# A change to a kernel

A Trainium2 kernel in Tile. Each change is traced through the code before it is run; then its result is given, and at the end why.

## The inputs

From the reference program:

~~~python
D_MODEL = 1024
BATCH = 1
SEQ = 1024
DEPTH = 1
DEC_BATCH = 1
DEC_SEQ = 1024
PAST_LEN = 128
N_MEM = 256
DA_HEADS = 4
DA_DH = D_MODEL // 16
DA_DV = 2 * DA_DH
DA_W = DA_HEADS * DA_DV
CV_W = D_MODEL // 4
CONV_K = 3
MX_HEADS = 4
MX_DH = D_MODEL // 16
MX_W = MX_HEADS * MX_DH
MIX_W = DA_W + CV_W + MX_W
QK_W = 2 * DA_HEADS * DA_DH
SPLITS = (QK_W, QK_W, DA_W, DA_W, CV_W, CV_W, CV_W, CV_W, MX_W, MX_W)
IN_W = sum(SPLITS)
ROPE_THETA = 500000.0
ROT_DIM = DA_DH // 4
Q_BLOCK = 128
ALPHA = (2 * DEPTH) ** 0.25
BETA = (8 * DEPTH) ** -0.25
LN_EPS = 1e-5
kernel_name = "hybrid_diffattn_shortconv_memxattn_encoder"
_first_inputs = setup_inputs
_narrow_inputs = setup_inputs
~~~

The reference program's inputs, by name, type and shape:

~~~text
x_prompt: float32 [1, 1024, 1024]
x_sample: float32 [1, 1024, 1024]
mem_prompt: float32 [1, 256, 1024]
mem_sample: float32 [1, 256, 1024]
in_ln_g: float32 [1024]
in_ln_b: float32 [1024]
w_in: float32 [1, 1024, 3584]
w_mem_kv: float32 [1, 1024, 512]
lam_q1: float32 [1, 64]
lam_k1: float32 [1, 64]
lam_q2: float32 [1, 64]
lam_k2: float32 [1, 64]
subln_g: float32 [1, 128]
conv_w: float32 [1, 3, 256]
w_o: float32 [1, 1024, 1024]
ln_g: float32 [1, 1024]
ln_b: float32 [1, 1024]
~~~

## The kernel

This version passes the check below.

~~~python
import heapq
import math
from contextlib import ExitStack
import numpy as np
import concourse.bass as bass
import concourse.tile as tile
from concourse import mybir
from concourse.masks import make_identity
from concourse._compat import with_exitstack
F32 = mybir.dt.float32
F32R = mybir.dt.float32r
AF = mybir.ActivationFunctionType
ALU = mybir.AluOpType
AX = mybir.AxisListType
PSUM = bass.MemoryType.PSUM
DRAM = bass.MemoryType.DRAM
P = 128
D = 1024
S = 1024
HS = 512
KB = D // P
H = 4
DH = 64
NMEM = 256
ROT = 16
THETA = 500000.0
ALPHA = 2.0 ** 0.25
EPS = 1e-5
LAM_INIT = 0.8 - 0.6 * math.exp(0.0)
QSCALE = DH ** -0.5
Q0, K0, V0, G0 = 0, 512, 1024, 1536
CB, CC, CH, CG = 2048, 2304, 2560, 2816
QM, GM = 3072, 3328
MKV = 3584
X1, X2, X3 = 3000, 4200, 6200
PD = 1000
T0, T1 = 2500, 17000
N0, G1 = 14500, 2000
XL, Y1 = 24000, 3500
P2 = 2000
WS = 2500, 5000
W0, W1 = 2500, 1500
LAG = 2200
FD = 800
RD = 2500
MD = 800
SETS = (("Q", 4), ("K", 4), ("V", 4), ("G", 4), ("CB", 2), ("CC", 2), ("CH", 2), ("CG", 2),
        ("QM", 2), ("GM", 2), ("MK", 2), ("MV", 2))
TILE = {}
for _n, _c in SETS:
    for _j in range(_c):
        TILE[_n, _j] = len(TILE)
NT = len(TILE)
SWAP = list(range(8, 16)) + list(range(8)) + list(range(16, 32))
MEMORDER = (0, 2, 1, 3)
def rope_tables():
    inv = (np.float32(THETA) ** (-np.arange(0, ROT, 2, dtype=np.float32) / np.float32(ROT))).astype(np.float32)
    ang = np.arange(S, dtype=np.float32)[:, None] * inv[None, :]
    cos, sin = np.cos(ang).astype(np.float32).T, np.sin(ang).astype(np.float32).T
    out = np.zeros((P, 2, S), np.float32)
    out[:, 0] = 1.0
    for r in (0, DH):
        out[r:r + 8, 0], out[r + 8:r + 16, 0] = cos, cos
        out[r:r + 8, 1], out[r + 8:r + 16, 1] = -sin, sin
    return out
class Flow:
    def __init__(self):
        self.t, self.n, self.due = 0.0, 0, []
    def pe(self, ns):
        self.t += ns
        while self.due and self.due[0][0] <= self.t:
            heapq.heappop(self.due)[2]()
    def after(self, ns, fn):
        done = []
        def once():
            if not done:
                done.append(True)
                fn()
        self.n += 1
        heapq.heappush(self.due, (self.t + ns, self.n, once))
        return once
    def flush(self):
        while self.due:
            self.t = max(self.t, self.due[0][0])
            heapq.heappop(self.due)[2]()
@with_exitstack
def encoder(ctx, tc, x0, x1, xt0, xt1, memt, wt, wo, cols, lam4, rope, ln_rows, y0, y1):
    nc = tc.nc
    X, XT, Y = (x0, x1), (xt0, xt1), (y0, y1)
    fl = Flow()
    after = fl.after
    ctx.enter_context(tc.manual_schedule())
    pool = ctx.enter_context(tc.tile_pool(name="sb", bufs=1))
    dram = ctx.enter_context(tc.tile_pool(name="dr", bufs=1, space=DRAM))
    psS = ctx.enter_context(tc.tile_pool(name="psS", bufs=2, space=PSUM))
    psF = ctx.enter_context(tc.tile_pool(name="psF", bufs=1, space=PSUM))
    psX = ctx.enter_context(tc.tile_pool(name="psX", bufs=1, space=PSUM))
    psO = ctx.enter_context(tc.tile_pool(name="psO", bufs=1, space=PSUM))
    BUFS = dict(wraw=2, wh=2, wl=2, kh=2, kl=2, qh=3, ql=3, vh=2, vl=2, e0=8, ev=5, gt=2, og=2, r0=4, small=16)
    def sb(shape, dt, tag, name):
        return pool.tile(shape, dt, tag=tag, name=name, bufs=BUFS.get(tag, 1))
    def bank(shape, name):
        return psX.tile(shape, F32, tag="x", name=name)
    dma = nc.sync.dma_start
    V, G, A, T = nc.vector, nc.gpsimd, nc.scalar, nc.tensor
    def hi_of(out, x, scale=1.0):
        G.tensor_scalar(out, x, scale, 1.0, op0=ALU.mult, op1=ALU.mult)
    def lo_of(out, x, hi, eng=None):
        (eng or V).tensor_tensor(out, x, hi.bitcast(F32), op=ALU.subtract)
    def flat(t, offset, ap):
        return bass.AP(tensor=t.tensor, offset=t.offset + offset, ap=ap)
    const = {}
    def constants():
        ident = const["ident"] = pool.tile([P, P], F32, name="ident")
        make_identity(nc, ident)
        ones = const["ones"] = pool.tile([P, 1], F32, name="ones")
        G.memset(ones, 1.0)
        mhalf = const["mhalf"] = pool.tile([P, 8], F32, name="mhalf")
        G.memset(mhalf, -0.5)
        ccol = const["ccol"] = pool.tile([P, 32], F32, name="ccol")
        dma(ccol, cols)
        lamt = const["lamt"] = sb([P, 4, DH], F32, "gt", "lamt")
        dma(lamt, flat(lam4, 0, [[0, P], [DH, 4], [1, DH]]))
        const["rope"] = pool.tile([P, 2, S], F32, name="ropet")
    def small_constants():
        ccol, lamt = const["ccol"], const["lamt"]
        gain = const["gain"] = pool.tile([P, 1], F32, name="gain")
        V.tensor_scalar(gain, ccol[:, 22:23], 0.5 * (1.0 - LAM_INIT), None, op0=ALU.mult)
        cwh = const["cwh"] = pool.tile([P, 2, 3], F32, name="cwh")
        V.tensor_scalar(cwh, ccol[:, 16:22].rearrange("p (j k) -> p j k", j=2), 0.5, None, op0=ALU.mult)
        lpr = sb([P, 2, DH], F32, "sq", "lpr")
        V.tensor_tensor(lpr[:, 0], lamt[:, 0], lamt[:, 1], op=ALU.mult)
        V.tensor_tensor(lpr[:, 1], lamt[:, 2], lamt[:, 3], op=ALU.mult)
        ls = pool.tile([P, 2], F32, name="ls")
        V.reduce_sum(ls, lpr, axis=AX.X)
        le = pool.tile([P, 2], F32, name="le")
        A.activation(le, ls, AF.Exp)
        lam = pool.tile([P, 1], F32, name="lam")
        V.tensor_scalar(lam, le[:, 0:1], le[:, 1:2], LAM_INIT, op0=ALU.subtract, op1=ALU.add)
        lamneg = const["lamneg"] = pool.tile([P, 1], F32, name="lamneg")
        V.tensor_scalar(lamneg, lam, -1.0, None, op0=ALU.mult)
    def dt_(shape, name):
        return dram.tile(shape, F32, name=name)
    g_d = [dt_([H, P, S], f"gate{g}") for g in range(2)]
    gm_d = [dt_([2, P, S], f"gm{g}") for g in range(2)]
    km_d = dt_([2, P, 2 * NMEM], "km")
    vm_d = dt_([4, P, NMEM], "vm")
    mix_d = [[dt_([KB, P, HS], f"mix{g}_{i}") for i in range(2)] for g in range(2)]
    st_d = [dt_([2, S], f"stat{g}") for g in range(2)]
    stats = [pool.tile([P, 2, 8], F32, name=f"st{g}") for g in range(2)]
    hT, W = {}, {}
    def new_hT(half):
        for k in range(KB):
            for n in "hl":
                hT[n, k, half] = sb([P, HS], F32R, f"{n}{k}_{half}", f"hT{n}{k}_{half}")
    def row_stats(g, t, xt):
        st = stats[g]
        bs = sb([P, 2, 6], F32, "small", "bs")
        for j in range(2):
            V.bn_stats(bs[:, j, :], xt[:, j * HS:(j + 1) * HS])
        mv = sb([P, 2], F32, "small", "mv")
        V.bn_aggr(mv, bs)
        nm = sb([P, 2], F32, "small", "nm")
        V.tensor_scalar(nm[:, 0:1], mv[:, 0:1], -1.0, None, op0=ALU.mult)
        V.tensor_scalar(nm[:, 1:2], mv[:, 1:2], EPS, None, op0=ALU.add)
        def finish():
            G.tensor_tensor(st[:, 1, t:t + 1], nm[:, 1:2], const["mhalf"][:, 0:1], op=ALU.pow)
            G.tensor_tensor(st[:, 0, t:t + 1], nm[:, 0:1], st[:, 1, t:t + 1], op=ALU.mult)
        after(PD, finish)
    xs = []
    def load_x(t):
        xs.append(sb([P, D], F32, ("kh", "kh", "kl", "kl", "vh", "vh", "vl", "vl")[t], "x"))
        dma(xs[t], X[0][t * P:(t + 1) * P, :])
    def norm_tile(t):
        st = stats[0]
        A.activation(xs[t], xs[t], AF.Identity, bias=st[:, 0, t:t + 1], scale=st[:, 1, t:t + 1])
    def norm_transpose(half, kb):
        gcol, bcol = const["ccol"][:, 0:8], const["ccol"][:, 8:16]
        pt = psS.tile([P, S], F32, tag="s", name="pt")[:, 0:HS]
        for i in range(4):
            T.transpose(pt[:, i * P:(i + 1) * P], xs[4 * half + i][:, kb * P:(kb + 1) * P], const["ident"])
        hf = sb([P, HS], F32, "ev", "hf")
        A.activation(hf, pt, AF.Identity, bias=bcol[:, kb:kb + 1], scale=gcol[:, kb:kb + 1])
        hi_of(hT["h", kb, half], hf)
        lo_of(hT["l", kb, half], hf, hT["h", kb, half])
        fl.pe(440)
    def keep_stats(g):
        def turn():
            pw = bank([16, P], "pst")
            T.transpose(pw, stats[g].rearrange("p i t -> p (i t)"), const["ident"])
            rw = sb([16, P], F32, "sq", "strw")
            A.activation(rw, pw, AF.Copy)
            fl.pe(110)
            after(800, lambda: dma(st_d[g].rearrange("i (t c) -> (i t) c", c=P), rw))
        extra.append((fl.t, turn))
    def stats_step(t):
        x = sb([P, D], F32, "cu" if t % 2 else "cy", "xs")
        dma(x, X[1][t * P:(t + 1) * P, :])
        def run():
            row_stats(1, t, x)
            if t == 7:
                after(3000, lambda: keep_stats(1))
        after(5000, run)
    def norm_rows(g, half, gap, tag, tag2, times, xs=None):
        gcol, bcol = const["ccol"][:, 0:8], const["ccol"][:, 8:16]
        rows = sb([P, 2, HS], F32, tag, "strow")
        dma(rows, flat(st_d[g], half * HS, [[0, P], [S, 2], [1, HS]]))
        shifts = sb([P, 2, HS], F32, tag2, "shifts")
        c = slice(half * HS, half * HS + HS)
        def step(kb):
            if xs:
                x = xs[kb // 2][:, kb % 2]
            else:
                x = sb([P, HS], F32, "ev", "xt")
                dma(x, XT[g][kb * P:(kb + 1) * P, c])
            hi, lo = hT["h", kb, half], hT["l", kb, half]
            gk, bk, shift = gcol[:, kb:kb + 1], bcol[:, kb:kb + 1], shifts[:, kb % 2]
            after(times[0], lambda: A.activation(shift, rows[:, 0], AF.Identity, bias=bk, scale=gk))
            after(times[0], lambda: V.scalar_tensor_tensor(x, x, gk, rows[:, 1], op0=ALU.mult, op1=ALU.mult))
            def close():
                if g:
                    G.tensor_tensor(x, x, shift, op=ALU.add)
                    hi_of(hi, x)
                else:
                    V.tensor_tensor(x, x, shift, op=ALU.add)
                    A.activation(hi, x, AF.Copy)
            after(times[1], close)
            after(times[2], lambda: lo_of(lo, x, hi))
        for kb in range(KB):
            after(kb * gap, lambda kb=kb: step(kb))
    raws, split = {}, {}
    def weights_load(key, c=slice(0, D)):
        if key not in raws:
            raws[key] = sb([P, D], F32, "wraw", "wraw")
        elif c.start == 0:
            return
        dma(raws[key][:, c], wt[TILE[key]][:, c])
    def weights_split(key, eng=None, parts=1):
        if key not in split:
            weights_load(key)
            raw = raws.pop(key)
            wh = sb([P, D], F32R, "wh", "wh")
            wl = sb([P, D], F32R, "wl", "wl")
            halves = [slice(i * HS, (i + 1) * HS) for i in range(2)]
            if parts > 1:
                for c in halves:
                    hi_of(wh[:, c], raw[:, c])
                    lo_of(wl[:, c], raw[:, c], wh[:, c], G)
            elif fillers.i < n_first:
                A.activation(wh, raw, AF.Copy) if fillers.i < 4 else hi_of(wh, raw)
                for c, e in zip(halves, (V, G)):
                    lo_of(wl[:, c], raw[:, c], wh[:, c], e)
            else:
                hi_of(wh, raw)
                if eng is V:
                    after(1500, lambda: lo_of(wl, raw, wh, V))
                else:
                    lo_of(wl, raw, wh, G)
            split[key] = wh, wl
    class Fillers:
        def __init__(self, items):
            self.items = items
            self.i = self.k = self.bank = 0
            self.tiles = [(it[0], it[1]) if it[0] not in ("do", "out") else None for it in items]
        def done(self):
            return self.i >= len(self.items)
        def ahead(self, i):
            out = []
            for key in self.tiles[i:]:
                if key is not None and (not out or out[-1] != key):
                    out.append(key)
                if len(out) == 3:
                    break
            return out
        def step(self):
            while not self.done() and self.items[self.i][0] == "do":
                self.items[self.i][1]()
                self.i += 1
            if self.done():
                return False
            name, j, g, half = self.items[self.i]
            if name == "out":
                outs[8 * g + j].passes(half, self.k)
                self.k += 1
                if self.k == KB:
                    self.i += 1
                    self.k = 0
                return True
            key = (name, j)
            if self.k == 0:
                keys = self.ahead(self.i)
                for old in [o for o in split if o not in keys[:2]]:
                    del split[old]
                weights_split(key)
                self.keys = keys
                self.ps = self.next_bank(f"p{name}")
            wh, wl = split[key]
            kb, ps = self.k, self.ps
            k = slice(kb * P, (kb + 1) * P)
            if name in ("MK", "MV"):
                hh, hl = memh[kb][:, 0], memh[kb][:, 1]
            else:
                hh, hl = hT["h", kb, half], hT["l", kb, half]
            T.matmul(ps, wh[:, k], hh, start=kb == 0, stop=False)
            T.matmul(ps, wh[:, k], hl, start=False, stop=False)
            T.matmul(ps, wl[:, k], hh, start=False, stop=kb == KB - 1)
            self.k += 1
            if self.k == 1:
                if len(self.keys) > 1:
                    weights_split(self.keys[1], None if self.tiles[self.i] == self.tiles[self.i - 1] or self.i < n_first else V)
                if len(self.keys) > 2:
                    weights_load(self.keys[2])
            if self.k == KB:
                self.i += 1
                self.k = 0
                EVAC[name](ps, j, g, half)
            fl.pe(650)
            return True
        def next_bank(self, name):
            self.bank ^= 1
            return psF.tile([P, HS], F32, tag=f"f{self.bank}", name=name)
        def left(self):
            return sum(KB for it in self.items[self.i:] if it[0] != "do") - self.k
    def store(dst, src, ns=1500):
        after(ns, lambda: dma(dst, src))
    QT, KT = {}, {}
    def rotated(ps, half, scale, outs):
        c, r = slice(half * HS, half * HS + HS), const["rope"]
        sw = sb([P, HS], F32, "ev", "sw")
        V.stream_shuffle(sw, ps, SWAP)
        t = sb([P, HS], F32, "ev", "rt")
        V.tensor_tensor(t, ps, r[:, 0, c], op=ALU.mult)
        hi, lo = outs
        def join():
            G.tensor_tensor(sw, sw, r[:, 1, c], op=ALU.mult)
            G.tensor_tensor(t, t, sw, op=ALU.add)
            after(RD, lambda: A.activation(hi, t, AF.Copy, scale=scale))
            after(RD + 1000, lambda: V.scalar_tensor_tensor(
                lo, t, scale, hi.bitcast(F32), op0=ALU.mult, op1=ALU.subtract))
        after(1500, join)
    def evac_q(ps, j, g, half):
        QT[g, j, half] = [sb([P, HS], F32R, tag, tag) for tag in ("qh", "ql")]
        rotated(ps, half, QSCALE, QT[g, j, half])
    def evac_k(ps, j, g, half):
        if (g, j) not in KT:
            KT[g, j] = [sb([P, S], F32R, tag, tag) for tag in ("kh", "kl")]
        rotated(ps, half, 1.0, [t[:, half * HS:half * HS + HS] for t in KT[g, j]])
    vhl = {}
    def evac_v(ps, j, g, half):
        s = sb([P, HS], F32, "ev", "vs")
        A.activation(s, ps, AF.Copy)
        if half == 0:
            vhl[g, j] = (sb([P, 8, P], F32R, "vh", "vh"), sb([P, 8, P], F32R, "vl", "vl"))
        vh, vl = (t[:, 4 * half:4 * half + 4, :] for t in vhl[g, j])
        def turn():
            pt = bank([P, 4, P], "pvt")
            for i in range(4):
                T.transpose(pt[:, i, :], s[:, i * P:(i + 1) * P], const["ident"])
            vt = sb([P, 4, P], F32, "ev", "vt")
            A.activation(vt, pt, AF.Copy)
            after(1500, lambda: hi_of(vh, vt))
            after(3000, lambda: lo_of(vl, vt, vh))
            fl.pe(440)
        extra.append((fl.t + 3000, turn))
    def silu2(out, ps):
        th = sb([P, HS], F32, "ev", "tanh")
        A.activation(th, ps, AF.Tanh, scale=0.5)
        V.scalar_tensor_tensor(out, th, 1.0, ps, op0=ALU.add, op1=ALU.mult)
    def evac_gate(dst):
        def go(ps, j, g, half):
            s = sb([P, HS], F32, "ev", "gs")
            silu2(s, ps)
            store(dst[g][j, :, half * HS:half * HS + HS], s, 2500)
        return go
    def evac_qm(ps, j, g, half):
        if j:
            hi, lo = [sb([P, HS], F32R, tag, tag) for tag in ("qh", "ql")]
        else:
            if half == 0:
                cv["qm"] = [sb([P, S], F32R, tag, tag) for tag in ("kh", "kl")]
            hi, lo = [t[:, half * HS:half * HS + HS] for t in cv["qm"]]
        QT[g, "m", j, half] = hi, lo
        t = sb([P, HS], F32, "ev", "qms")
        A.activation(t, ps, AF.Copy, scale=QSCALE)
        after(1500, lambda: hi_of(hi, t))
        after(3000, lambda: lo_of(lo, t, hi))
    cv = {}
    def evac_cc(ps, j, g, half):
        s = sb([P, HS], F32, "ev", "ccs")
        A.activation(s, ps, AF.Copy)
        cv["c", half] = s
    def evac_ch(ps, j, g, half):
        if half == 0:
            cv["u"] = sb([P, S + 2], F32, "cu", "u")
            G.memset(cv["u"][:, 0:1], 0.0)
            G.memset(cv["u"][:, S + 1:S + 2], 0.0)
        u = cv["u"]
        V.tensor_tensor(u[:, 1 + half * HS:1 + half * HS + HS], ps, cv["c", half], op=ALU.mult)
        if half == 1:
            y = cv["y"] = sb([P, S], F32, "cy", "yc")
            cwh = const["cwh"]
            G.tensor_scalar(y, u[:, 0:S], cwh[:, j, 0:1], 1.0, op0=ALU.mult, op1=ALU.mult)
            for k in (1, 2):
                for i in range(2):
                    c = slice(i * HS, i * HS + HS)
                    after(1500 * (2 * k + i), lambda c=c, k=k: V.scalar_tensor_tensor(
                        y[:, c], u[:, k + c.start:k + c.stop], cwh[:, j, k:k + 1], y[:, c], op0=ALU.mult, op1=ALU.add))
    def evac_cb(ps, j, g, half):
        y = cv["y"][:, half * HS:half * HS + HS]
        V.tensor_tensor(y, ps, y, op=ALU.mult)
    def evac_cg(ps, j, g, half):
        s2 = sb([P, HS], F32, "ev", "s2")
        silu2(s2, ps)
        y = cv["y"]
        def join():
            G.tensor_tensor(s2, s2, y[:, half * HS:half * HS + HS], op=ALU.mult)
            store(mix_d[g][half][4 + j], s2, 2000)
        after(2000, join)
    memh = []
    def load_mem(kb):
        raw = sb([P, HS], F32, ("th", "tl", "og", "cu")[kb % 4], "mraw")
        dma(raw, memt[kb])
        memh.append([sb([P, 2, HS], F32R, "e0", "memh"), raw])
    def split_mem(kb):
        t, raw = memh[kb]
        A.activation(t[:, 0], raw, AF.Copy)
        lo_of(t[:, 1], raw, t[:, 0])
        memh[kb] = t
    def evac_mk(ps, j, g, half):
        s = sb([P, HS], F32, "ev", "mks")
        A.activation(s, ps, AF.Copy)
        store(km_d[j], s)
    def evac_mv(ps, j, g, half):
        s = sb([P, HS], F32, "ev", "mvs")
        A.activation(s, ps, AF.Copy)
        def turn():
            pt = bank([P, 4, P], "pmt")
            for i in range(4):
                T.transpose(pt[:, i, :], s[:, i * P:(i + 1) * P], const["ident"])
            o = sb([P, 4, P], F32, "ev", "mvo")
            A.activation(o, pt, AF.Copy)
            fl.pe(440)
            store(vm_d.rearrange("t p c -> p t c")[:, :, j * P:(j + 1) * P], o)
        extra.append((fl.t + 2000, turn))
    EVAC = dict(Q=evac_q, K=evac_k, V=evac_v, G=evac_gate(g_d), CB=evac_cb, CC=evac_cc, CH=evac_ch,
                CG=evac_cg, QM=evac_qm, GM=evac_gate(gm_d), MK=evac_mk, MV=evac_mv)
    extra = []
    def run_extra():
        while extra:
            due = min(extra, key=lambda x: x[0])
            if due[0] > fl.t:
                return
            extra.remove(due)
            due[1]()
    class Job:
        def __init__(self, g, h, half):
            self.g, self.h, self.half = g, h, half
            self.mem = h is None
            self.tiles, self.late = [], []
        def load_memory(self):
            g = self.g
            self.kraw = sb([P, 2, NMEM], F32, "ev", "kmraw")
            dma(self.kraw, km_d.rearrange("j p c -> p j c")[:, :, g * NMEM:(g + 1) * NMEM])
            self.vraw = sb([P, 2, NMEM], F32, "ev", "vmraw")
            dma(self.vraw, vm_d[2 * g:2 * g + 2].rearrange("t p c -> p t c"))
        def split_memory(self):
            kh, kl = sb([P, 2, NMEM], F32R, "kmh", "kmh"), sb([P, 2, NMEM], F32R, "kml", "kml")
            A.activation(kh, self.kraw, AF.Copy)
            v = sb([P, 8, 2, DH], F32R, "vm", "vmst")
            raw = self.vraw.rearrange("p t (h d) -> p (t h) d", d=DH)
            hi_of(v[:, :, 0, :], raw)
            def low():
                lo_of(kl, self.kraw, kh)
                lo_of(v[:, :, 1, :], raw, v[:, :, 0, :])
            after(LAG, low)
            self.k = kh, kl
            self.v = v
        def load_gates(self):
            self.gt = []
            for p in range(2 if self.mem else 1):
                gt = sb([P, HS], F32, "gt", "gt")
                src = gm_d[self.g][p] if self.mem else g_d[self.g][self.h]
                dma(gt, src[:, self.half * HS:self.half * HS + HS])
                self.gt.append(gt)
        def score(self, qt):
            if self.mem:
                return self.score_mem(qt)
            g, h = self.g, self.h
            ps = [psS.tile([P, S], F32, tag="s", name="ps") for c in range(2)]
            (qh, ql), (kh, kl) = QT[g, h, self.half], KT[g, h]
            for j in range(2):
                n = slice(j * HS, j * HS + HS)
                for i, (q, k) in enumerate(((qh, kh), (qh, kl), (ql, kh))):
                    for c in range(2):
                        r = slice(c * DH, c * DH + DH)
                        T.matmul(ps[c][:, n], q[r, qt * P:(qt + 1) * P], k[r, n], start=i == 0, stop=i == 2)
            if qt == 0:
                self.r0 = sb([P, 4], F32, "r0", "r0")
            sm = sb([P, 2], F32, "small", "sm")
            mx = sb([P, 2], F32, "small", "mx")
            e = [sb([P, S], F32, f"e{c}", f"e{c}") for c in range(2)]
            for c in range(2):
                V.tensor_reduce(mx[:, c:c + 1], ps[c], AX.X, ALU.max, negate=True)
                A.activation(e[c], ps[c], AF.Exp, bias=mx[:, c:c + 1], accum_out=sm[:, c:c + 1])
            r = sb([P, 2], F32, "small", "r")
            def combine():
                st = sb([P, 1], F32, "small", "ssum")
                V.reciprocal(r, sm)
                V.tensor_scalar(st, sm[:, 0:1], r[:, 1:2], const["lamneg"], op0=ALU.mult, op1=ALU.mult)
                V.tensor_copy(self.r0[:, qt:qt + 1], r[:, 0:1])
                V.scalar_tensor_tensor(e[0], e[1], st, e[0], op0=ALU.mult, op1=ALU.add)
            self.late.append(after(4500, combine))
            self.tiles.append(e[0])
            fl.pe(1400)
        def score_mem(self, qt):
            ps = psS.tile([P, S], F32, tag="s", name="ps")
            kh, kl = self.k
            for j in range(2):
                qh, ql = QT[self.g, "m", j, self.half]
                for i, (q, k) in enumerate(((qh, kh), (qh, kl), (ql, kh))):
                    for c in range(2):
                        r = slice(c * DH, c * DH + DH)
                        n = c * HS + j * NMEM
                        T.matmul(ps[:, n:n + NMEM], q[r, qt * P:(qt + 1) * P], k[r, j, :], start=i == 0, stop=i == 2)
            mx = sb([P, 4], F32, "small", "mxm")
            V.tensor_reduce(mx, ps.rearrange("p (h m) -> p h m", h=4), AX.X, ALU.max, negate=True)
            e = sb([P, S], F32, "e0", "em")
            sm = sb([P, 4], F32, "small", "smm")
            for h in range(H):
                s = slice(h * NMEM, (h + 1) * NMEM)
                A.activation(e[:, s], ps[:, s], AF.Exp, bias=mx[:, h:h + 1], accum_out=sm[:, h:h + 1])
            r = sb([P, 4], F32, "small", "rm")
            def norm(h):
                if h == 0:
                    V.reciprocal(r, sm)
                s = slice(h * NMEM, (h + 1) * NMEM)
                G.tensor_scalar(e[:, s], e[:, s], r[:, h:h + 1], 1.0, op0=ALU.mult, op1=ALU.mult)
            for h in range(H):
                self.late.append(after(3000 + MD * h, lambda h=h: norm(h)))
            self.tiles.append(e)
            fl.pe(800)
        def turn(self, s):
            while self.late:
                self.late.pop(0)()
            b = 2 * (MEMORDER[s] if self.mem else s)
            pt = psS.tile([P, S], F32, tag="s", name="pt")
            for u in range(2):
                for i in range(4):
                    T.transpose(pt[:, u * HS + i * P:u * HS + (i + 1) * P],
                                self.tiles[i][:, (b + u) * P:(b + u + 1) * P], const["ident"])
            th = sb([P, S], F32R, "th", "th")
            tl = sb([P, S], F32R, "tl", "tl")
            def halves():
                A.activation(th, pt, AF.Copy)
                self.t = th, tl, after(1200, lambda: lo_of(tl, pt, th))
            self.t = th, tl, after(400, halves)
            fl.pe(880)
        def av(self, s):
            while len(self.t) > 2:
                fn = self.t[2]
                self.t = self.t[:2]
                fn()
            th, tl = self.t
            if s == 0 or self.mem:
                self.po = psO.tile([P, HS], F32, tag="o", name="po")
            for u in range(2):
                c = slice(u * HS, u * HS + HS)
                if self.mem:
                    v = self.v[:, u * 4 + s].rearrange("p s d -> p (s d)")
                    T.matmul(self.po, v, th[:, c], start=u == 0, stop=False)
                    T.matmul(self.po, v, tl[:, c], start=False, stop=u == 1)
                else:
                    k, end = 2 * s + u, s == 3 and u == 1
                    vh, vl = vhl[self.g, self.h]
                    T.matmul(self.po, vh[:, k, :], th[:, c], start=k == 0, stop=False)
                    T.matmul(self.po, vl[:, k, :], th[:, c], start=False, stop=False)
                    T.matmul(self.po, vh[:, k, :], tl[:, c], start=False, stop=end)
            fl.pe(920 if self.mem else 1380)
            if self.mem:
                self.end_mem(s)
            elif s == 3:
                self.end_head()
        def end_mem(self, h):
            po, p, r0 = self.po, h // 2, (h % 2) * DH
            bot = sb([DH, HS], F32, "sq", "bot")
            A.activation(bot, po[DH:P, :], AF.Copy)
            if h % 2 == 0:
                self.og = sb([P, HS], F32, "og", "ogm")
            og = self.og
            V.tensor_tensor(og[r0:r0 + DH, :], po[0:DH, :], bot, op=ALU.add)
            if h % 2 == 1:
                gt = self.gt[p]
                V.scalar_tensor_tensor(og, og, 0.5, gt, op0=ALU.mult, op1=ALU.mult)
                store(mix_d[self.g][self.half][6 + p], og)
        def end_head(self):
            po = self.po
            self.sq = sb([P, HS], F32, "sq", "sq")
            A.activation(self.sq, po, AF.Square)
            self.og = sb([P, HS], F32, "og", "og")
            V.scalar_tensor_tensor(self.og, po, const["gain"], self.gt[0], op0=ALU.mult, op1=ALU.mult)
            extra.append((fl.t + 5000, self.rms))
        def rms(self):
            pr = bank([P, 4], "pr")
            for i in range(4):
                T.matmul(pr[:, i:i + 1], self.sq[:, i * P:(i + 1) * P], const["ones"], start=True, stop=True)
            ms, r0 = sb([P, 4], F32, "small", "ms"), self.r0
            V.scalar_tensor_tensor(ms, pr, 1.0 / P, r0, op0=ALU.mult, op1=ALU.mult)
            rs = sb([P, 4], F32, "small", "rs")
            G.tensor_tensor(ms, ms, r0, op=ALU.mult)
            G.tensor_scalar(ms, ms, 1.0, EPS, op0=ALU.mult, op1=ALU.add)
            G.tensor_tensor(ms, ms, const["mhalf"][:, 0:4], op=ALU.pow)
            G.tensor_tensor(rs, ms, r0, op=ALU.mult)
            g, h, half, og = self.g, self.h, self.half, self.og
            rd = dram.tile([4, P], F32, name=f"rd{g}_{h}_{half}")
            def rows():
                pw = bank([4, P], "pw")
                T.transpose(pw, rs, const["ident"])
                rw = sb([4, P], F32, "sq", "rw")
                V.tensor_copy(rw, pw)
                fl.pe(110)
                after(1500, lambda: dma(rd, rw))
                after(5000, lambda: spread())
                def spread():
                    self.rb = sb([P, HS], F32, "sq", "rb")
                    dma(self.rb, flat(rd, 0, [[0, P], [1, HS]]))
                def fin():
                    G.tensor_tensor(og, og, self.rb, op=ALU.mult)
                    store(mix_d[g][half][h], og)
                after(9500, fin)
            extra.append((fl.t + 6000, rows))
            fl.pe(100)
    def job_steps(job, prev, nxt):
        out = []
        memory = nxt and nxt.mem and not job.mem
        for s in range(4):
            out.append([lambda s=s: job.score(s)])
            out.append([])
            if prev:
                out.append([lambda s=s: prev.turn(s)])
                out.append([])
                out.append([lambda s=s: prev.av(s)])
            if prev and s == (0 if prev.mem else 1):
                out[-1].append(prev.load_gates)
            if s == 1:
                if memory:
                    out[-1].append(nxt.load_memory)
            if s == 2 and memory:
                out[-1].append(nxt.split_memory)
            if s == 3 and nxt and nxt.mem and job.mem:
                out[-1].append(lambda: (setattr(nxt, "k", job.k), setattr(nxt, "v", job.v)))
        return out
    def run(steps, until):
        total = fillers.left() - sum(KB for it in fillers.items[until:] if it[0] != "do")
        done = 0
        for n, step in enumerate(steps):
            for fn in step:
                fn()
            while done < total * (n + 1) // len(steps):
                fillers.step()
                done += 1
                run_extra()
    def load_wo(n, gap):
        def step(kb):
            raw = sb([P, HS], F32, "ev", "woraw")
            dma(raw, wo[kb * P:(kb + 1) * P, n * HS:(n + 1) * HS])
            wh = sb([P, HS], F32R, f"h{kb}_{n}", f"woh{kb}_{n}")
            wl = sb([P, HS], F32R, f"l{kb}_{n}", f"wol{kb}_{n}")
            W[kb, n] = wh, wl
            def split():
                hi_of(wh, raw)
                after(1200, lambda: lo_of(wl, raw, wh))
            after(WS[n], split)
        for kb in range(KB):
            after(kb * gap, lambda kb=kb: step(kb))
    W["rows"] = []
    def load_rows():
        i = len(W["rows"])
        for tag in ("wh", "wl"):
            r = sb([P, D], F32, tag, f"lnrow{i}")
            dma(r, flat(ln_rows, len(W["rows"]) * D, [[0, P], [1, D]]))
            W["rows"].append(r)
    class Out:
        def __init__(self, g, t):
            self.g, self.t = g, t
        def load(self):
            g, t = self.g, self.t
            self.mr = sb([P, KB, P], F32, "wraw", "mraw")
            dma(self.mr, mix_d[g][t // 4].rearrange("k p c -> p k c")[:, :, (t % 4) * P:(t % 4 + 1) * P])
            self.xt = sb([P, D], F32, ("kh", "kl", "cu", "cy", "e1", "kh", "e0", "e0")[t] if g == 0 else "e0", "xr")
            dma(self.xt, X[g][t * P:(t + 1) * P, :])
        def prepare(self):
            tags = ("e1", "kl") if (self.g, self.t) == (0, 1) else ("vh", "vl")
            self.mh = sb([P, KB, P], F32R, tags[0], "mixh")
            A.activation(self.mh, self.mr, AF.Copy)
            self.ml = sb([P, KB, P], F32R, tags[1], "mixl")
            self.late = after(1500, lambda: lo_of(self.ml, self.mr, self.mh))
        def residual(self):
            xt, st = self.xt, stats[self.g]
            ag, ab = W["rows"][0:2]
            A.activation(xt, xt, AF.Identity, bias=st[:, 0, self.t:self.t + 1], scale=st[:, 1, self.t:self.t + 1])
            after(1000, lambda: V.tensor_tensor(xt, xt, ag, op=ALU.mult))
            for n in range(2):
                c = slice(n * HS, n * HS + HS)
                after(2200 + 2000 * n, lambda c=c: G.tensor_tensor(xt[:, c], xt[:, c], ab[:, c], op=ALU.add))
        def passes(self, n, kb):
            if kb == 0:
                self.ps = fillers.next_bank("pout")
                self.late()
            wh, wl = W[kb, n]
            for ti, (a, b) in enumerate(((self.mh, wh), (self.mh, wl), (self.ml, wh))):
                T.matmul(self.ps, a[:, kb, :], b, start=kb == 0 and ti == 0, stop=kb == KB - 1 and ti == 2)
            if kb == KB - 1:
                c = slice(n * HS, n * HS + HS)
                V.tensor_tensor(self.xt[:, c], self.ps, self.xt[:, c], op=ALU.add)
                if n == 0:
                    self.bs = sb([P, 2, 6], F32, "small", "bso")
                V.bn_stats(self.bs[:, n, :], self.xt[:, c])
                if n == 1:
                    self.finish()
            fl.pe(650)
        def finish(self):
            lg, lb = W["rows"][2:4]
            mv = sb([P, 2], F32, "small", "mvo")
            V.bn_aggr(mv, self.bs)
            ve = sb([P, 1], F32, "small", "veo")
            G.tensor_scalar(ve, mv[:, 1:2], 1.0, EPS, op0=ALU.mult, op1=ALU.add)
            G.tensor_tensor(ve, ve, const["mhalf"][:, 0:1], op=ALU.pow)
            y = self.xt
            def centre(c):
                V.scalar_tensor_tensor(y[:, c], y[:, c], mv[:, 0:1], lg[:, c], op0=ALU.subtract, op1=ALU.mult)
            def scale(c):
                V.scalar_tensor_tensor(y[:, c], y[:, c], ve, lb[:, c], op0=ALU.mult, op1=ALU.add)
                dst = Y[self.g][self.t * P:(self.t + 1) * P, c]
                if self.g == 0 and self.t < 4:
                    store(dst, y[:, c], 3000)
                else:
                    A.dma_start(dst, y[:, c])
            for n in range(2):
                c = slice(n * HS, n * HS + HS)
                after(FD * n, lambda c=c: centre(c))
                after(FD * (2 + n), lambda c=c: scale(c))
    def items(g, names, halves):
        return [(n.rstrip("0123456789"), int(n.lstrip("BCGHKMQV") or 0), g, half)
                for n in names.split() for half in halves]
    both, last, tail = (0, 1), "G3 QM0 QM1 GM0 GM1", "GM0 GM1 CB1 CG1"
    plan = [
        [(0, "V0 G0", (1,)), (0, "K1", both)], [(0, "Q1 V1 CC0", both)], [(0, "G1 CH0 CB0", both)],
        [(0, "CG0 Q2 K2 V2", both)], [(0, "G2 CC1 CH1", both)], [(0, "CB1 Q3 K3 V3", both)],
        [(0, "CG1", both), (0, last, (0,))], [(0, last, (1,))],
        [(1, "Q0 K0 V0 G0 G1", (0,))], [(1, "G1 G0 V0 K0 Q0", (1,))],
        [(1, "K1 V1", both)], [(1, "Q1 CC0", both)], [(1, "CH0 CB0", both)], [(1, "Q2 K2 V2", both)],
        [(1, "G2 CG0", both)], [(1, "Q3 K3 V3", both)], [(1, "G3 QM0", both), (1, "QM1", (0,))],
        [(1, "QM1", (1,)), (1, "CC1 CH1", both)], [(1, tail, (0,))], [(1, tail, (1,))],
    ]
    its = [("MK", 0, 0, 0), ("MK", 1, 0, 0), ("MV", 0, 0, 0), ("MV", 1, 0, 0)]
    its += items(0, "V0 G0 Q0 K0", (0,)) + items(0, "K0 Q0", (1,))
    n_first = len(its)
    until = []
    for group in plan:
        for g, names, halves in group:
            its += items(g, names, halves)
        until.append(len(its))
    outs = [Out(g, t) for g in range(2) for t in range(8)]
    def start_out():
        outs[0].load()
        outs[1].load()
        after(4000, outs[0].prepare)
    def rows_out():
        load_rows()
        after(3000, lambda: [G.tensor_scalar(r, r, ALPHA, 1.0, op0=ALU.mult, op1=ALU.mult) for r in W["rows"][:2]])
        after(4000, outs[0].residual)
    def ahead(t, what, ns=0):
        def go():
            for w in what.split():
                after(ns, getattr(outs[t], w)) if ns else getattr(outs[t], w)()
        return ("do", go)
    n_last = len(its) - 1
    its[n_last:] = [("do", rows_out), its[n_last], ("do", load_rows), ("do", outs[1].prepare), ("do", lambda: load_wo(1, W1))]
    its[n_last - 1:n_last - 1] = [("do", lambda: after(1500, start_out))]
    until[-1] = len(its)
    its += [ahead(2, "load"), ("out", 0, 0, 0), ahead(1, "residual"), ahead(2, "prepare", P2), ("out", 1, 0, 0), ahead(2, "residual"),
            ahead(3, "load"), ("out", 2, 0, 0), ("out", 0, 0, 1), ahead(3, "prepare residual"), ahead(4, "load"),
            ("out", 1, 0, 1), ("out", 2, 0, 1)]
    for t in range(3, 16):
        its += [("out", t % 8, t // 8, 0)]
        if t < 15:
            its += [ahead(t + 1, "prepare residual")]
        if t < 14:
            its += [ahead(t + 2, "load")]
        its += [("out", t % 8, t // 8, 1)]
    fillers = Fillers(its)
    early = []
    jobs = [Job(g, h, half) for g in range(2) for h in (0, 1, 2, 3, None) for half in range(2)]
    a, b = slice(0, HS), slice(HS, D)
    weights_load(("MK", 0), a)
    load_mem(0)
    weights_load(("MK", 0), b)
    for kb in range(1, KB):
        load_mem(kb)
    weights_load(("MK", 1), a)
    weights_load(("MK", 1), b)
    constants()
    load_x(0)
    load_x(1)
    weights_split(("MK", 0), parts=2)
    weights_load(("MV", 0))
    load_x(2)
    load_x(3)
    for kb in range(KB):
        split_mem(kb)
    weights_split(("MK", 1), parts=2)
    new_hT(0)
    new_hT(1)
    small_constants()
    for t in range(8):
        if t > 3:
            after(2500 + 1500 * (t - 4), lambda t=t: load_x(t))
        at = T0 + 1600 * t if t < 4 else T1 + 1600 * (t - 4)
        after(at, lambda t=t: row_stats(0, t, xs[t]))
        if t < 4:
            after(at + 1700, lambda t=t: norm_tile(t))
    after(T1 + 4 * 1600 + 1500, lambda: keep_stats(0))
    after(T1, lambda: dma(const["rope"], rope))
    xq = []
    def load_xt():
        for k in range(4):
            xq.append(sb([P, 2, HS], F32, "e0", "xq"))
            dma(xq[k], xt0[2 * k * P:2 * (k + 1) * P, HS:S].rearrange("(k p) c -> p k c", p=P))
    after(XL, load_xt)
    after(T1 + 4 * 1600 + 4000, lambda: norm_rows(0, 1, G1, "e1", "cu", (Y1, Y1 + 1000, Y1 + 2500), xq))
    for kb in range(KB):
        early.append((N0 + 900 * kb, lambda kb=kb: norm_transpose(0, kb)))
    while fillers.i < n_first:
        fillers.step()
        run_extra()
        while early and early[0][0] <= fl.t:
            early.pop(0)[1]()
    prev = None
    for n, job in enumerate(jobs):
        if n == 19:
            load_wo(0, W0)
        if n < 2:
            for i in range(4):
                after(1000 + 8000 * i, lambda t=4 * n + i: stats_step(t))
        if n in (7, 8):
            new_hT(n - 7)
            norm_rows(1, n - 7, 3300, *(("cu", "cy") if n == 8 else ("cy", "cu")), (X1, X2, X3))
        run(job_steps(job, prev, jobs[n + 1] if n + 1 < len(jobs) else None), until[n])
        prev = job
    for s in range(4):
        if s == 0:
            prev.load_gates()
        prev.turn(s)
        for k in range(6):
            fillers.step()
            run_extra()
        prev.av(s)
        for k in range(3):
            fillers.step()
            run_extra()
    while not fillers.done():
        fillers.step()
    fl.flush()
def kernel(x_prompt, x_sample, mem_prompt, mem_sample, in_ln_g, in_ln_b, w_in, w_mem_kv,
           lam_q1, lam_k1, lam_q2, lam_k2, subln_g, conv_w, w_o, ln_g, ln_b):
    import concourse.bacc as bacc
    from concourse.bass_utils import run_bass_kernel_spmd
    def a(v):
        return np.asarray(v)
    w = np.concatenate([a(w_in)[0], a(w_mem_kv)[0]], axis=1)
    wt = w.reshape(KB, P, NT, P).transpose(2, 1, 0, 3).reshape(NT, P, KB * P)
    memt = np.concatenate([a(mem_prompt)[0].T, a(mem_sample)[0].T], axis=1).reshape(KB, P, 2 * NMEM)
    cols = np.zeros((P, 32), np.float32)
    cols[:, 0:8] = a(in_ln_g).reshape(KB, P).T
    cols[:, 8:16] = a(in_ln_b).reshape(KB, P).T
    cols[:, 16:22] = a(conv_w)[0].reshape(3, 2, P).transpose(2, 1, 0).reshape(P, 6)
    cols[:, 22] = a(subln_g)[0]
    lam4 = np.concatenate([a(lam_q1), a(lam_k1), a(lam_q2), a(lam_k2)], axis=0)
    ln_rows = np.stack([a(in_ln_g), a(in_ln_b), a(ln_g).reshape(-1), a(ln_b).reshape(-1)])
    arrays = {
        "x0": a(x_prompt)[0], "x1": a(x_sample)[0], "xt0": a(x_prompt)[0].T, "xt1": a(x_sample)[0].T, "memt": memt, "wt": wt,
        "wo": a(w_o)[0], "cols": cols, "lam4": lam4, "rope": rope_tables(), "ln_rows": ln_rows,
    }
    arrays = {f"in_{n}": np.ascontiguousarray(v) for n, v in arrays.items()}
    nc = bacc.Bacc("TRN2", target_bir_lowering=False, num_devices=1, dynamic_dma_scratch_size=1024)
    args = [nc.dram_tensor(n, v.shape, mybir.dt.from_np(v.dtype), kind="ExternalInput").ap() for n, v in arrays.items()]
    args += [nc.dram_tensor(f"out_{i}", (S, D), F32, kind="ExternalOutput").ap() for i in range(2)]
    with tile.TileContext(nc) as tc:
        encoder(tc, *args)
    r = run_bass_kernel_spmd(nc, [arrays], core_ids=[0])
    return tuple(r.results[0][f"out_{i}"].reshape(1, S, D) for i in range(2))
~~~

## The check

Each version is built for the chip and then run in the instruction-level simulator with its race detector on. The run must end, and the outputs must be finite and agree with the reference within bounds. A version can fail by a data race, a semaphore race, a deadlock, NaN or inf, wrong values, a read of memory that it has not written, or a refusal by the build. The simulator fills memory that was never written with NaN and refuses most reads of bytes that still belong to an earlier tile. Tile gives a tile its slot at its first write; tiles of one tag take their slots in the order in which the code first writes them, while other ready work may be reordered; a deadlock over slots is found when the kernel is built.

## Change 1, to the kernel above

~~~diff
--- before.py
+++ after.py
@@ -44,6 +44,7 @@
 FD = 800
 RD = 2500
 MD = 800
+XB = 2600
 SETS = (("Q", 4), ("K", 4), ("V", 4), ("G", 4), ("CB", 2), ("CC", 2), ("CH", 2), ("CG", 2),
         ("QM", 2), ("GM", 2), ("MK", 2), ("MV", 2))
 TILE = {}
@@ -188,7 +189,7 @@
         def turn():
             pw = bank([16, P], "pst")
             T.transpose(pw, stats[g].rearrange("p i t -> p (i t)"), const["ident"])
-            rw = sb([16, P], F32, "sq", "strw")
+            rw = sb([16, P], F32, "ev", "strw")
             A.activation(rw, pw, AF.Copy)
             fl.pe(110)
             after(800, lambda: dma(st_d[g].rearrange("i (t c) -> (i t) c", c=P), rw))
@@ -444,14 +445,15 @@
         extra.append((fl.t + 2000, turn))
     EVAC = dict(Q=evac_q, K=evac_k, V=evac_v, G=evac_gate(g_d), CB=evac_cb, CC=evac_cc, CH=evac_ch,
                 CG=evac_cg, QM=evac_qm, GM=evac_gate(gm_d), MK=evac_mk, MV=evac_mv)
-    extra = []
+    extra, busy = [], [0.0]
     def run_extra():
         while extra:
             due = min(extra, key=lambda x: x[0])
-            if due[0] > fl.t:
+            if due[0] > fl.t or busy[0] > fl.t:
                 return
             extra.remove(due)
             due[1]()
+            busy[0] = fl.t + XB
     class Job:
         def __init__(self, g, h, half):
             self.g, self.h, self.half = g, h, half
@@ -552,7 +554,7 @@
             tl = sb([P, S], F32R, "tl", "tl")
             def halves():
                 A.activation(th, pt, AF.Copy)
-                self.t = th, tl, after(1200, lambda: lo_of(tl, pt, th))
+                self.t = th, tl, after(1800, lambda: lo_of(tl, pt, th))
             self.t = th, tl, after(400, halves)
             fl.pe(880)
         def av(self, s):
@@ -582,12 +584,11 @@
                 self.end_head()
         def end_mem(self, h):
             po, p, r0 = self.po, h // 2, (h % 2) * DH
-            bot = sb([DH, HS], F32, "sq", "bot")
-            A.activation(bot, po[DH:P, :], AF.Copy)
             if h % 2 == 0:
                 self.og = sb([P, HS], F32, "og", "ogm")
             og = self.og
-            V.tensor_tensor(og[r0:r0 + DH, :], po[0:DH, :], bot, op=ALU.add)
+            A.activation(og[r0:r0 + DH, :], po[DH:P, :], AF.Copy)
+            V.tensor_tensor(og[r0:r0 + DH, :], po[0:DH, :], og[r0:r0 + DH, :], op=ALU.add)
             if h % 2 == 1:
                 gt = self.gt[p]
                 V.scalar_tensor_tensor(og, og, 0.5, gt, op0=ALU.mult, op1=ALU.mult)
@@ -618,32 +619,33 @@
                 rw = sb([4, P], F32, "sq", "rw")
                 V.tensor_copy(rw, pw)
                 fl.pe(110)
-                after(1500, lambda: dma(rd, rw))
-                after(5000, lambda: spread())
+                after(2500, lambda: dma(rd, rw))
+                after(12000, lambda: spread())
                 def spread():
                     self.rb = sb([P, HS], F32, "sq", "rb")
                     dma(self.rb, flat(rd, 0, [[0, P], [1, HS]]))
                 def fin():
                     G.tensor_tensor(og, og, self.rb, op=ALU.mult)
                     store(mix_d[g][half][h], og)
-                after(9500, fin)
+                after(17000, fin)
             extra.append((fl.t + 6000, rows))
             fl.pe(100)
-    def job_steps(job, prev, nxt):
+    def job_steps(job, prev, prev2, nxt):
         out = []
         memory = nxt and nxt.mem and not job.mem
         for s in range(4):
             out.append([lambda s=s: job.score(s)])
-            out.append([])
-            if prev:
-                out.append([lambda s=s: prev.turn(s)])
-                out.append([])
-                out.append([lambda s=s: prev.av(s)])
+            if s == 0 and prev2:
+                out[-1].append(lambda: prev2.av(3))
+            if s and prev:
+                out[-1].append(lambda s=s: prev.av(s - 1))
             if prev and s == (0 if prev.mem else 1):
                 out[-1].append(prev.load_gates)
-            if s == 1:
-                if memory:
-                    out[-1].append(nxt.load_memory)
+            out.append([lambda s=s: prev.turn(s)] if prev else [])
+            out += [[], []]
+            if s == 1 and memory:
+                out[-1].append(nxt.load_memory)
+            out.append([])
             if s == 2 and memory:
                 out[-1].append(nxt.split_memory)
             if s == 3 and nxt and nxt.mem and job.mem:
@@ -835,7 +837,7 @@
         run_extra()
         while early and early[0][0] <= fl.t:
             early.pop(0)[1]()
-    prev = None
+    prev = prev2 = None
     for n, job in enumerate(jobs):
         if n == 19:
             load_wo(0, W0)
@@ -845,19 +847,20 @@
         if n in (7, 8):
             new_hT(n - 7)
             norm_rows(1, n - 7, 3300, *(("cu", "cy") if n == 8 else ("cy", "cu")), (X1, X2, X3))
-        run(job_steps(job, prev, jobs[n + 1] if n + 1 < len(jobs) else None), until[n])
-        prev = job
+        run(job_steps(job, prev, prev2, jobs[n + 1] if n + 1 < len(jobs) else None), until[n])
+        prev, prev2 = job, prev
     for s in range(4):
+        prev.av(s - 1) if s else prev2.av(3)
         if s == 0:
             prev.load_gates()
-        prev.turn(s)
-        for k in range(6):
+        for k in range(2):
             fillers.step()
             run_extra()
-        prev.av(s)
-        for k in range(3):
+        prev.turn(s)
+        for k in range(7):
             fillers.step()
             run_extra()
+    prev.av(3)
     while not fillers.done():
         fillers.step()
     fl.flush()
~~~

### Trace

1. Diff in order.
 - `XB = 2600` is new.
 - `strw` moves from tag `sq` (1 slot) to `ev` (5).
 - `run_extra` gains `busy`, so extras (pool `psX`, tag `x`) start at least 2600 apart.
 - `lo_of(tl, pt, th)` moves from 1200 to 1800, which holds a `psS` slot longer.
 - `end_mem` drops `bot` and copies into `og[r0:r0+DH]`.
 - `rows` delays become 2500, 12000 and 17000 (tags `sq`, `og`, DRAM `rd`).
 - `job_steps` runs `av` one turn late, with `prev2.av(3)` in the next job; every s has five steps.
 - The driver tail is rewritten to match.

2. Does `av` still cover every turn once? Job n runs `prev2.av(3)`, turn 0, `av(0)`, turn 1, `av(1)`, turn 2, `av(2)`, turn 3. Job n+1 then runs that job's `av(3)` as `prev2`. Job 0 has neither predecessor, and job 1 has no `prev2`. The tail runs `prev2.av(3)` for job 18, turns 0 to 3 of job 19, and a last `prev.av(3)`. `self.t` belongs to the Job, and `av(s-1)` precedes `turn(s)`, so one `th`/`tl` slot suffices. `po` is likewise finished by `end_head` or `end_mem` before the next `av(0)`.

3. Could a score need a `psS` slot whose last reader is traced later? `reduce(ps)` would then stand ahead of `lo_of(tl, pt, th)` on the Vector queue, a cycle. With turn at t0, `halves` is due at t0+400 and runs in `fl.pe(880)` at t0+880; `lo_of` is due at t0+2680. The smallest groups have 32 fillers over 20 steps. From turn to the next score four steps give at least 6 fillers, 3900 ns, reaching t0+4780. For s=3 the counts run 25 to 32, seven fillers. The low part always precedes the score.

4. Gates, tag `gt`, 2 slots. `prev2.av(3)` stands before `prev.load_gates` in step 0, so `end_head` has read `self.gt[0]` before a memory job takes two slots. In job 10, `end_mem(3)` of job 8 comes before job 9's gates. For an ordinary job, gates load at s=1 and serve at the next job's start. In the tail, `prev2.av(3)` also precedes the load.

5. V tiles, 2 slots. Head 0 (jobs 0, 1) is now last read in job 3 step 0; V2 is computed last in job 3. For g=1, V2 falls in job 13 and head 0's last `av(3)` is job 13 step 0; V3 is in job 15 and head 1 ends at job 15 step 0. `mixh` of `outs[0]` is prepared late in job 19, after step 0. `r0` has 4 slots: jobs n, n+1 and n+2 make three live.

6. `sq`, 1 slot: does the rms chain end before the next Square? From T: 5000, 6000, 110, 17000, hence T+28110 plus waits. The shortest period between two `end_head` calls is 4*(1400+1380+880)+32*650 = 35440. In the 32-filler groups both extras fall inside filler runs, so each wait is at most about 650. Busy could add 2600 when a V turn collides, but groups with V between two heads have at least 48 fillers. The 32-filler V group (job 10) has no `end_head`. `fin` is therefore traced first. `rd` is written at +2500 and read at +12000.

7. `og`, 2 slots. Job 7's `og` starts in job 9 step 0 and lives to about T+29.7k. `ogm` p=0 is taken at s=1 and stored 1500 after s=2; p=1 is wanted at s=3, about T+27.3k, while job 7's tile is still live. Is a slot available? Slots come from those released, so p=0's slot serves; three are never needed. A strict rotation would instead wait for `fin`; that leaves some doubt, but the description is a free pool.

8. Does `busy` delay the stats row past its reader? `keep_stats(0)` is due at 24900 and `norm_rows` at 27400. Walking the early phase: the MV0 turn runs at about 17570, so busy is about 20610. Transposes bring the clock to 21510, and fillers to 24760, then 25410. There `keep_stats` is called and its turn runs at once; the DMA to `st_d[0]` is due about 26320, before 27400. MV1's turn (due 26110) then waits until 28120. The row is written before it is read, with about 1000 ns to spare.

9. `ev` slots. MV1's `mvs` plus `strw`, later `vt`, `tanh` and `gs`: at most four. The tight place is job 7, where `load_memory` is one step earlier. With 40 fillers, loading comes after filler 16, with two `x` tiles and `qms` live: five. The next `x` DMA, near 19880, may find no slot until `qms` or an old `x` is released. Is that a cycle? Those releases need only Vector and Pool work that does not stand behind this Sync DMA, so it merely waits. QM1's evacuation at filler 24 finds about three held. `split_memory` follows filler 28 and `low` lands within step 15, before GM0's two tiles at filler 32. Job 17 holds two `ccs` plus `kraw` and `vraw`: four. No closed cycle appears.

10. `end_mem` operands. For h odd, ScalarE reads PSUM partitions 64..127 and writes SBUF 64..127; for h even it writes 0..63. The add takes `po[0:DH]` (PSUM, start 0) and `og[64:128]` (SBUF, start 64). The Trainium skill's vector engine page says the compiler compares start partitions of SBUF inputs of one instruction; here there is one SBUF input and one PSUM input, so neither refusal nor hang follows. Output and in1 are the same elements, so the in-place add is harmless. Both halves of `og` are written before the gate multiply. Values are unchanged: bottom plus top.

11. Memory operands. `load_memory` (s=1) still precedes `split_memory` (s=2), and `setattr` of `k`, `v` stays at s=3. `self.v` is read until job 11 step 0, while the next split is in job 17. Late stores to `mix_d[1]` end well before `outs[8]` and later ones load.

12. Weighing: no certain fault was found. The riskiest new point is a `score` that needs a `psS` slot while `pt` awaits `lo_of`; the step layout `out += [[], []]` with at least six fillers closes it. Remaining doubt lies in slot pressure on `og` and `ev` and the mixed-partition add. The forecast is a pass.

Verdict before the run: it passes the check (chance of passing: 77 in 100).

### Result

The version passed the check. It also gave the right result on a Trainium2 chip.

## Why change 1 passed

A near version deadlocked:

~~~text
DeadlockException: Deadlock detected!
Tile bot_9219 (needed by I-9220, InstActivation from kernel.py::588) is waiting for a slot of tag 'ev' of pool 'sb' (bufs=5); all of that tag's slots are held by woraw_9161, woraw_9173, woraw_9184, woraw_9198, woraw_9215.
If the tiles on a line above must be live at the same time, raise bufs= for their tag or give some of them another tag.
  line 892, in kernel: with tile.TileContext(nc) as tc:
~~~

From that version to this one:

~~~diff
--- before.py
+++ after.py
@@ -585,10 +585,9 @@
         def end_mem(self, h):
             po, p, r0 = self.po, h // 2, (h % 2) * DH
-            bot = sb([DH, HS], F32, "ev", "bot")
-            A.activation(bot, po[DH:P, :], AF.Copy)
             if h % 2 == 0:
                 self.og = sb([P, HS], F32, "og", "ogm")
             og = self.og
-            V.tensor_tensor(og[r0:r0 + DH, :], po[0:DH, :], bot, op=ALU.add)
+            A.activation(og[r0:r0 + DH, :], po[DH:P, :], AF.Copy)
+            V.tensor_tensor(og[r0:r0 + DH, :], po[0:DH, :], og[r0:r0 + DH, :], op=ALU.add)
             if h % 2 == 1:
                 gt = self.gt[p]
~~~

The fragile place is the scratch tile of `end_mem`. The near version took `bot` from `ev`, five slots, and its message shows all five held by `woraw` tiles while the activation into `bot` waits.

They likely come from `load_wo(1, W1)`. Its "do" item stands behind the last filler of the last job, so it runs at the first `fillers.step()` of the tail. A load starts every 1500, and its last reader, `lo_of(wl, raw, wh)`, comes 5000 + 1200 = 6200 after it, so five are live at once. `load_wo(0, W0)` holds about two: 2500 apart, 3700 long.

By the message the activation waits for a slot. The `lo_of` reads that free one likely stand behind the add that needs `bot` on the Vector queue, whose written order `tc.manual_schedule()` fixes, so the wait closes on itself. That order is inferred.

This version writes `A.activation(og[r0:r0 + DH, :], po[DH:P, :], AF.Copy)` and adds in place, so `end_mem` asks for no `ev` slot. Keeping `bot` in `sq`, one slot, beside the `rows` chain that now ends with `after(17000, fin)`, would likely have collided too (not run).

The new add has one PSUM and one SBUF input, so the skill's warning on two SBUF inputs in different quadrants does not apply. The rule that a tile needs a free slot of its tag comes from the message; the delays come from the code.

The trace in hindsight. The trace forecast a pass without testing the real risk. Step 10 rightly cleared the new operands of `end_mem`, but no step asked what slot the removed `bot` would have needed, and `woraw` is never counted.

Step 9, "The tight place is job 7": false. `load_wo(1, W1)` alone fills all five `ev` slots near the end.

Step 6, "the shortest period ... = 35440": false. Job 18 scores at 800 with 32 fillers, giving 4*(800+1380+880)+32*650 = 33040, still above 28110.

Step 6, "groups with V between two heads have at least 48 fillers": false. Job 8 computes V0 in a 40-filler group.

Step 6, "The 32-filler V group (job 10)": job 0 is another.

The pass settles the `og` doubt of step 7, which rested on a guess about slot choice, and the `ev` doubt.

To carry over. When a delayed schedule moves a short scratch tile, count every live tile of its tag where it is first written, including late prefetches: interval between loads against delay to the last reader. Writing the scratch value into the result tile needs no slot, provided the operand partitions stay legal.
